# A change to a kernel

A Trainium2 kernel in raw Bass for eight cores. Each change is traced through the code before it is run; then its result is given, and at the end why.

## The inputs

From the reference program:

~~~python
D_MODEL = 1024
BATCH = 1
SEQ = 4096
DEPTH = 1
GRID_W = 64
CTX_LEN = 256
D_MIX = D_MODEL
D_A = D_MIX // 2
D_B = D_MIX - D_A
CHUNK = 128
SGU_GROUPS = 4
SGU_CH = D_A // SGU_GROUPS
NA_HEAD_DIM = 64
NA_HEADS = D_B // NA_HEAD_DIM
WIN_R = 8
WIN_C = 16
D_IN = 3 * D_A + 4 * D_B
BRANCH_WIDTHS = (D_A, D_A, D_A, D_B, D_B, D_B, D_B)
SPLIT_POINTS = tuple(int(s) for s in np.cumsum(BRANCH_WIDTHS)[:-1])
KV_START = 3 * D_A + D_B
KV_END = 3 * D_A + 3 * D_B
EPS = 1e-6
NEG_INF = -1e30
kernel_name = "hybrid_sgu_natten_prefix_block"
_drawn_inputs = setup_inputs
def setup_inputs(seed: int = 0) -> dict:
    key = jax.random.key(seed)
    ks = jax.random.split(key, 16)
    f32 = jnp.float32
    nrm = lambda k, shape: jax.random.normal(k, shape, dtype=f32)
    return {
        "x": nrm(ks[0], (BATCH, SEQ, D_MODEL)),
        "c": nrm(ks[1], (BATCH, D_MODEL)),
        "ctx": nrm(ks[2], (BATCH, CTX_LEN, D_MODEL)),
        "c_ctx": nrm(ks[3], (D_MODEL,)),
        "w_ada": nrm(ks[4], (DEPTH, D_MODEL, 3 * D_MODEL)) * (0.5 * D_MODEL ** -0.5),
        "b_ada": nrm(ks[5], (DEPTH, 3 * D_MODEL)) * 0.02,
        "norm_g": 1.0 + 0.02 * nrm(ks[6], (DEPTH, D_MODEL)),
        "w_in": nrm(ks[7], (DEPTH, D_MODEL, D_IN)) * D_MODEL ** -0.5,
        "sgu_norm_g": 1.0 + 0.02 * nrm(ks[8], (DEPTH, D_A)),
        "w_spatial": nrm(ks[9], (DEPTH, SGU_GROUPS, CHUNK, CHUNK)) * CHUNK ** -0.5,
        "b_spatial": nrm(ks[10], (DEPTH, SGU_GROUPS, CHUNK)) * 0.02,
        "q_norm_g": 1.0 + 0.02 * nrm(ks[11], (DEPTH, NA_HEAD_DIM)),
        "k_norm_g": 1.0 + 0.02 * nrm(ks[12], (DEPTH, NA_HEAD_DIM)),
        "rpb": nrm(ks[13], (DEPTH, NA_HEADS, 2 * WIN_R - 1, 2 * WIN_C - 1)) * 0.02,
        "w_out": nrm(ks[14], (DEPTH, D_MIX, D_MODEL)) * D_MIX ** -0.5,
    }
def setup_inputs(seed=0):
    import zlib
    import numpy as np
    out = dict(_drawn_inputs(seed))
    spreads = {}
    factors = {'ctx': 5.773,
     'b_ada': 6.379,
     'norm_g': 8.0,
     'sgu_norm_g': 8.0,
     'b_spatial': 8.0,
     'q_norm_g': 8.0,
     'k_norm_g': 8.0,
     'rpb': 8.0}
    for name, (base, spread) in spreads.items():
        noise = np.random.default_rng([zlib.crc32(name.encode()), seed]).standard_normal(out[name].shape)
        drawn = base * np.exp(spread * noise) if base else spread * noise
        out[name] = __import__('jax').numpy.asarray(drawn.astype(out[name].dtype))
    for name, factor in factors.items():
        out[name] = (out[name] * factor).astype(out[name].dtype)
    return out
~~~

## The kernel

This version passes the check below. Parts that the changes do not touch are left out, as marked.

~~~python
from contextlib import ExitStack
import numpy as np
import concourse.bass as bass
from concourse import mybir
F32 = mybir.dt.float32
F32R = mybir.dt.float32r
ACT = mybir.ActivationFunctionType
ALU = mybir.AluOpType
AX = mybir.AxisListType
CORES = 8
P = 128
D = 1024
KT = D // P
SEQ, CTX = 4096, 256
DA = 512
GROUPS = 4
H, DH = 8, 64
GW = 64
ROWS = SEQ // GW // CORES
OWN = ROWS * GW
OT = OWN // P
WR, WC = 8, 16
RPR, RPC = 2 * WR - 1, 2 * WC - 1
SLOTS = 2 * ROWS
LT = SLOTS * GW // P
TILES = LT + CTX // P
GR, HC = 4, 32
NG = OWN // P
KR, KC = GR + WR - 1, HC + WC // 2
LAT = KR * KC
KEYS = LAT + CTX
CR = 3
CHUNKS = [(r * KC, min(CR, KR - r) * KC) for r in range(0, KR, CR)] + [(LAT, P), (LAT + P, P)]
LC = len(CHUNKS) - 2
TR = KR + GR - 1
TPAD = HC - WC // 2
TW = RPC + 2 * TPAD + 1
ITEMS = NG * H
EPS = 1e-6
MASKED = 1e30
HIGHEST = 3.0e38
FIRST = OT
# ... lines 43 to 49 stand in the diff
SRING = 4
PARTS = ((0, 0), (0, 1), (1, 0))
V_STORES = 4
NKV, NIN, NW = 2 * KT, 7 * KT, 9 * KT
# ... lines 54 to 60 stand in the diff
COL_BANKS, TOK_BANKS = (0, 1, 2, 3), (4, 5, 6, 7)
B_SCORE = (2, 0)
# ... lines 63 to 68 stand in the diff
def k_bank(t):
    return FIRST_K[t] if t < FIRST else (7 if t % 2 else 5)
# ... lines 71 to 74 left out
    return late.index((t, job)) if (t, job) in late else t - 1 if job == "k" else None
def turn_bank(t):
    return B_TURN[(t + 1) % 3]
def build_program(nc):
# ... lines 79 to 85 left out
    wmod_d = inp("w_mod", [KT, P, 2 * D])
# ... lines 87 to 95 left out
    table_d = nc.dram_tensor("bias_tables", [NG, HC, H * TR, KC], F32, kind="Internal").ap()
    es = ExitStack()
    def sb(name, shape, dt=F32, stack=es):
        return stack.enter_context(nc.sbuf_tensor(name, shape, dt))
    def overlay(name, *stages):
        made, most = [], 0
        for stage in stages:
            with ExitStack() as here:
                made.append([sb(n, s, dt, here) for n, s, dt in stage])
            most = max(most, sum(int(np.prod(s[1:])) for _, s, _ in stage))
        sb(name, [P, most])
        return made
    def sem(name):
        return es.enter_context(nc.semaphore(name))
# ... lines 110 to 113 left out
    cond_tanh, pick = sb("cond_tanh", [P, 2 * KT]), sb("pick", [P, 2])
    gq = sb("gq_scaled", [P, 1])
    a_col, b_col = (sb(n, [P, 2, KT]) for n in ("a_col", "b_col"))
    minus_half, ones = sb("minus_half", [P, 16]), sb("ones", [P, 2])
# ... lines 118 to 121 left out
    bias, mask = [sb(f"bias{i}", [P, KEYS]) for i in range(BRING)], [sb(f"mask{i}", [P, LAT]) for i in range(2)]
    w_a = sb("w_a", [P, KT, 2, DA], F32R)
    raw = [sb(f"w_raw{i}", [P, DA]) for i in range(RAW)]
# ... lines 125 to 145 stand in the diff
        [("x_cols", [P, KT, P], F32), ("hf0", [P, GROUPS * P], F32), ("hf1", [P, GROUPS * P], F32)]
        + [(n, [P, KT, P], F32R) for n in ("s_hi0", "s_hi1", "s_lo0", "s_lo1")]
        + [("v_sb0", [P, DA], F32), ("v_sb1", [P, DA], F32)],
        [("spread_pad", [P, OT * DA], F32), ("gate_cond", [P, D], F32), ("gate_tanh", [P, D], F32),
         ("branch_pad", [P, 2 * OWN], F32), ("w_gate0", [P, D], F32), ("w_gate1", [P, D], F32)],
# ... lines 151 to 169 stand in the diff
    gate_cond_in = sem("gate_cond_in")
    x_in = [sem(f"x_in{i}") for i in range(2)]
    x_first_in = [sem(f"x_first_in{i}") for i in range(KT // 2)]
    wmod_in = [sem(f"w_mod_in{i}") for i in range(3)]
    raw_in = [sem(f"w_raw_in{i}") for i in range(RAW)]
# ... lines 175 to 178 left out
    bias_in = [sem(f"bias_in{i}") for i in range(BRING)]
# ... lines 180 to 183 left out
        sem(n) for n in ("consts_ready", "cond_tanhed", "cond_cleared", "cond_made", "picked", "pick_made"))
    mods_summed, mods_taken, mods_turned, cols_made = (
        sem(n) for n in ("mods_summed", "mods_taken", "mods_turned", "cols_made"))
# ... lines 187 to 195 stand in the diff
    squared, summed, meaned, rooted, qk_normed = (sem("qk_squared"), sem("qk_summed"), sem("qk_meaned"),
# ... lines 197 to 204 left out
    branch_used = sem("branch_used")
    ga_done, ga_tanhed, ga_silued, outa_made, outa_rounded = (
        sem("ga_done"), sem("ga_tanhed"), sem("ga_silued"), sem("outa_made"), sem("outa_rounded"))
    gate_tanhed, gate_cond_ready, gate_used, gate_summed, gate_spread, gate_made = (
        sem(n) for n in ("gate_tanhed", "gate_cond_ready", "gate_used", "gate_summed",
                         "gate_spread", "gate_made"))
# ... lines 211 to 226 left out
    def split_count(n):
# ... lines 228 to 234 stand in the diff
        ks = slice(4 * half, 4 * half + 4)
        return s_hi[t % 2][:, ks], s_lo[t % 2][:, ks]
    def three_products(bank, left, right, first, last):
        nc.tensor.matmul(bank, left[0], right[0], start=first, stop=False)
        nc.tensor.matmul(bank, left[0], right[1], start=False, stop=False)
        return nc.tensor.matmul(bank, left[1], right[0], start=False, stop=last)
    def key_places(t):
        at = SLOT_OF[t] * GW if t < LT else SLOTS * GW + (t - LT) * P
        hi, lo = (k_T[:, part, :, at:at + P] for part in range(2))
        return banks[:, turn_bank(t)].rearrange("p (h c) -> p h c", h=H // 2), hi, lo
    def query_piece(t, row):
        groups, at = slice(t // 2 * 2, t // 2 * 2 + 2), slice(2 * (t % 2) + row, P, GR)
        src = banks[:, TOK_BANKS[t]].rearrange("p (h r b c) -> p h r b c", h=H // 2, r=2, b=2)[:, :, row]
        return src, *(q[:, part, :, groups, at] for part in range(2))
    def group_tokens(ap, g):
        rg, half = divmod(g, 2)
        rows = ap[:, :, rg * GR * GW:(rg + 1) * GR * GW].rearrange("p a (r c) -> p a r c", c=GW)
        return rows[:, :, :, half * HC:(half + 1) * HC]
    with es, nc.Block() as block:
        @block.sync
        def _(sp):
            def load_x(t):
                if t >= FIRST + 2:
                    sp.wait_ge(x_squared, t - FIRST - 1)
                sp.dma_start(x_place(t)[:], x_d[t]).then_inc(x_arrived(t)[0], 16)
            def load_first(i):
                sp.dma_start(x_T[:, 2 * i:2 * i + 2].rearrange("p k c -> p (k c)"), x_first_d[i]
                             ).then_inc(x_first_in[i], 16)
            def load_columns(t):
                if t > FIRST:
                    sp.wait_ge(h_made, h_seq(t, 0))
# ... lines 266 to 273 stand in the diff
                sp.dma_start(raw[n % RAW][:], w_d[n]).then_inc(raw_in[n % RAW], 16)
            def store_v(t):
                sp.wait_ge(v_copied, t + 1)
                for half in range(2):
# ... lines 278 to 292 stand in the diff
            load_x(FIRST + 2)
# ... lines 294 to 296 left out
            for t in range(LATE, TILES):
# ... lines 298 to 303 left out
                if t - LATE < NG:
                    g = t - LATE
                    at = g // 2 * (H * TR * TW) + TPAD + WC - 1 - g % 2 * (WC // 2)
# ... lines 307 to 317 left out
            for b in range(2):
                sp.wait_ge(v_out[b], V_STORES * 16 * LT // 2)
            def load_gate(k):
                if k >= 2:
                    sp.wait_ge(gate_used, k - 1)
                sp.dma_start(w_gate[k % 2][:], wgate_d[k]).then_inc(wgate_in[k % 2], 16)
            def load_values(g, j):
                if g == 0 and j == 0:
# ... lines 326 to 332 stand in the diff
                rows = slice(GR * rg + CR * j, GR * rg + min(CR * (j + 1), KR))
                sp.dma_start(v_win[g % 2][j][0:CHUNKS[j][1], :], v_d[half, rows].rearrange("r c d -> (r c) d")
                             ).then_inc(vwin_in[g % 2][j], 16)
            def load_bias(t):
                if t >= BRING:
                    sp.wait_ge(added, t - BRING + 1)
                g, h = divmod(t, H)
                rows = bass.AP(table_d.tensor, (g * HC * H * TR + h * TR + GR - 1) * KC,
# ... lines 341 to 352 left out
            for n in range(NKV + KT, NIN):
# ... lines 354 to 356 left out
                if n == first_u:
                    sp.wait_ge(table_out, 16 * NG)
# ... lines 359 to 362 left out
                if n == first_u + BRING + 2:
                    load_mask(1)
                if n >= NIN - LC:
# ... lines 366 to 384 stand in the diff
            for n in range(NIN + KT + RAW, NW):
                load_w(n)
            for r in range(2 * OT):
                i, half = divmod(r, 2)
                sp.wait_ge(result_ready, r + 1)
# ... lines 390 to 394 left out
        def _(pool):
# ... lines 396 to 425 left out
            def split_w(n):
                pool.wait_ge(w_hi, n + 1)
                w = w_slot(n)
                nc.gpsimd.tensor_tensor(w[:, 1, :], raw[n % RAW][:], w[:, 0, :].bitcast(F32), ALU.subtract
                                        ).then_inc(w_split_pool, 1)
# ... lines 431 to 438 left out
            def mask_bias(t):
                g, b = t // H, t % BRING
                pool.wait_ge(bias_in[b], 16 * (t // BRING + 1))
# ... lines 442 to 455 stand in the diff
            def spread_rstd(t):
# ... lines 457 to 461 left out
            def tile_product(t, bank, weights, k):
                rows = slice(t * P, (t + 1) * P) if t < OT else slice(0, P)
# ... lines 464 to 466 left out
            def turn_heads(i, bank):
                pe.wait_ge(qk_normed, i + 1)
                for k in range(H // 2):
                    at = slice(k * P, (k + 1) * P)
                    last = nc.tensor.transpose(banks[:, bank, at], qkn[i % 2][:, at], ident[:])
                last.then_inc(turned, 1)
            def turn_keys(t):
# ... lines 474 to 478 left out
                    pe.wait_ge(turned_split, t - 2)
# ... lines 480 to 509 stand in the diff
            for t in range(FIRST):
                last = nc.tensor.transpose(banks[:, B_FIRST, t * P:(t + 1) * P],
                                           x_rstd[:, t:t + 1].to_broadcast([P, P]), ident[:])
            last.then_inc(first_spread, 1)
            turn_mods(0)
            for j in range(KT):
                pe.wait_ge(h_split, j + 1)
# ... lines 517 to 530 stand in the diff
                pe.wait_ge(qk_normed, t - 1 if t >= FIRST + 2 else FIRST_K.index(k_bank(t)) + 1)
                for k in range(KT):
                    last = tile_product(t, k_bank(t), w_a, k)
# ... lines 534 to 609 left out
            def score(u):
                g, pair = divmod(u, PAIRS)
                rg, half = divmod(g, 2)
                if u:
                    pe.wait_ge(added, 2 * u)
                else:
                    pe.wait_ge(ua_gelued, GROUPS)
                    pe.wait_ge(turned_split, TILES + OT)
                    pe.wait_ge(gate_made, 1)
                latent = [k_T[:, part, pair, 0:SLOTS * GW].rearrange("p (r c) -> p r c", c=GW)[
                    :, GR * rg:GR * rg + KR, half * TPAD:half * TPAD + KC] for part in range(2)]
                context = [k_T[:, part, pair, SLOTS * GW:] for part in range(2)]
                for keys, first, size in ((latent, -LAT, LAT), (context, 0, CTX)):
                    for q_part, k_part in PARTS:
                        for parity in range(2):
                            rows = slice(parity * DH, (parity + 1) * DH)
                            at = B_SCORE[parity] * DA + DA + first
                            last = nc.tensor.matmul(bank_pairs[:, at:at + size], q[rows, q_part, pair, g, :],
                                                    keys[k_part][rows], start=(q_part + k_part == 0), stop=(q_part == 1))
                last.then_inc(scored, 1)
            def turn_probs(t):
                pe.wait_ge(exped, t + 1)
                if t == 0:
                    pe.wait_ge(ga_silued, 2)
                else:
                    pe.wait_ge(p_copied_a, t)
                    pe.wait_ge(p_copied_d, t)
                for j, (first, n) in enumerate(CHUNKS):
                    at = B_PT * DA + j * P
                    last = nc.tensor.transpose(bank_pairs[0:n, at:at + P], scores[t % SRING][:, first:first + n], ident[:])
                last.then_inc(p_turned, 1)
# ... lines 641 to 661 left out
            def turn_denominators(g):
# ... lines 663 to 667 left out
                for a in range(GROUPS):
                    at = slice(a * P, (a + 1) * P)
                    last = nc.tensor.transpose(banks[:, B_O[1 - g % 2], at], rden[:, at], ident[:])
                last.then_inc(recip_turned, 1)
            def out_products(i, half, second):
                rows = slice(i * P, (i + 1) * P)
# ... lines 674 to 685 left out
            def between_gates(step):
                if step == 2:
# ... lines 688 to 698 stand in the diff
                if u % PAIRS == 0:
                    turn_denominators(u // PAIRS - 1)
            turn_probs(ITEMS - 2)
            pe.wait_ge(added, ITEMS)
            pe.wait_ge(branch_used, 2 * GROUPS)
# ... lines 704 to 723 left out
        def _(act):
            def round_w(n):
                act.wait_ge(raw_in[n % RAW], 16 * (n // RAW + 1))
                if n >= NKV + KT:
                    before, k = divmod(n - NKV - KT, KT)
                    if k < KT - 1 or n >= NIN + KT:
                        act.wait_ge(w_used, (KT - 1) * before + k + 1)
                    else:
                        act.wait_ge((q_done, gb_done, va_done, ua_done, ga_done)[before], GROUPS)
                elif n >= NKV:
                    act.wait_ge(k_done, TILES)
                nc.scalar.activation(w_slot(n)[:, 0, :], raw[n % RAW][:], ACT.Copy).then_inc(w_hi, 1)
# ... lines 736 to 741 left out
            def take_mods(j):
# ... lines 743 to 758 stand in the diff
                act.wait_ge(cols_made, j + 1)
                nc.scalar.activation(act_hi[:, j, 0:FIRST * P], x_T[:, j], ACT.Identity, scale=a_col[:, 0, j:j + 1],
                                     bias=b_col[:, 0, j:j + 1]).then_inc(h_rounded, 1)
            def round_h(t, half):
# ... lines 763 to 766 left out
                for k in range(4):
                    j, at = 4 * half + k, slice(k * P, (k + 1) * P)
# ... lines 769 to 781 left out
            def copy_v(t):
# ... lines 783 to 785 left out
                nc.scalar.activation(v_sb[t % 2][:] if t < LT else v_ctx[:, t - LT, :], banks[:, v_bank(t)],
                                     ACT.Copy).then_inc(v_copied, 1)
            def round_keys(t):
                act.wait_ge(turned, t + 1)
                src, hi, _ = key_places(t)
                nc.scalar.activation(hi, src, ACT.Identity, scale=cols[:, C_GK:C_GK + 1]).then_inc(turned_hi, 1)
            def round_queries(t):
                act.wait_ge(turned, TILES + t + 1)
                for row in range(2):
# ... lines 795 to 813 stand in the diff
            square_heads(1)
# ... lines 815 to 864 left out
            for t in range(OT):
# ... lines 866 to 872 left out
                for g in range(GROUPS):
                    at = slice(g * P, (g + 1) * P)
# ... lines 875 to 889 left out
            def exp_item(t):
                act.wait_ge(added, t + 1)
                g, h = divmod(t, H)
                if g >= 2 and h == 0:
                    act.wait_ge(recip_ready, g - 1)
                s = t % SRING
                nc.scalar.activation(scores[s][:], scores[s][:], ACT.Exp, scale=-1.0,
                                     bias=least[:, s:s + 1], accum_out=den[:, g % 2, h:h + 1]
# ... lines 898 to 906 stand in the diff
                                     banks[0:rows, B_PT].rearrange("p (j c) -> p j c", j=LC), ACT.Copy
                                     ).then_inc(p_copied_a, 1)
            def tanh_gate(c):
                act.wait_ge(ga_done, c + 1)
                act.wait_ge(branch_used, c + 1)
                nc.scalar.activation(branch[c][:], banks[:, TOK_BANKS[c]], ACT.Tanh, scale=0.5
                                     ).then_inc(ga_tanhed, 1)
            def round_outa(c):
# ... lines 915 to 934 stand in the diff
                    nc.scalar.activation(group_tokens(act_hi[:, 4:8], g), group_tokens(sg_T[:], g), ACT.Copy
                                         ).then_inc(outb_rounded, 1)
            act.wait_ge(outb_made, NG)
# ... lines 938 to 942 left out
        def _(dve):
            def split_w(n):
                dve.wait_ge(w_hi, n + 1)
                w = w_slot(n)
                nc.vector.tensor_tensor(w[:, 1, :], raw[n % RAW][:], w[:, 0, :].bitcast(F32), ALU.subtract
                                        ).then_inc(w_split, 1)
# ... lines 949 to 997 left out
            def split_queries(t):
                dve.wait_ge(turned_hi, TILES + t + 1)
                for row in range(2):
                    src, hi, lo = query_piece(t, row)
                    for b in range(2):
                        last = nc.vector.scalar_tensor_tensor(
                            out=lo[:, :, b], in0=src[:, :, b], scalar=gq[:], in1=hi[:, :, b].bitcast(F32),
# ... lines 1005 to 1027 stand in the diff
                nc.vector.tensor_scalar(hf[j % 2][:], x_T[:, j], a_col[:, 0, j:j + 1], b_col[:, 0, j:j + 1],
                                        ALU.mult, ALU.add).then_inc(h_made, 1)
                dve.wait_ge(h_made, j + 1)
# ... lines 1031 to 1036 stand in the diff
            nc.vector.scalar_tensor_tensor(out=cond_st[:, :, 0:2].rearrange("p k c -> p c k"), in0=halves(cond_tanh[:]),
                                           scalar=1.0, in1=halves(cols[:, C_COND:C_COND + 2 * KT]), op0=ALU.add,
                                           op1=ALU.mult).then_inc(cond_made, 1)
# ... lines 1040 to 1043 left out
            nc.vector.tensor_scalar(pick[:], pick[:], 0.5, None, ALU.mult).then_inc(pick_made, 1)
            dve.wait_ge(cols_in, 16)
# ... lines 1046 to 1065 stand in the diff
            mean_x(FIRST)
            mean_x(FIRST + 1)
# ... lines 1068 to 1188 left out
            def add_bias(t):
                dve.wait_ge(scored, t // 2 + 1)
                dve.wait_ge(bias_ready, t + 1)
                if t == 0:
                    dve.wait_ge(bias_cleared, BRING)
                if t >= SRING:
                    dve.wait_ge(p_turned, t - SRING + 1)
                at, s = B_SCORE[t % 2] * DA + DA - LAT, t % SRING
                nc.vector.tensor_tensor_reduce(
                    out=scores[s][:], in0=bank_pairs[:, at:at + KEYS], in1=bias[t % BRING][:], scale=1.0,
                    scalar=HIGHEST, op0=ALU.add, op1=ALU.min, accum_out=least[:, s:s + 1]
# ... lines 1200 to 1208 stand in the diff
                                      ).then_inc(p_copied_d, 1)
            def silu_gate(c):
                dve.wait_ge(ga_tanhed, c + 1)
                nc.vector.scalar_tensor_tensor(out=branch[c][:], in0=branch[c][:], scalar=1.0,
                                               in1=banks[:, TOK_BANKS[c]], op0=ALU.add, op1=ALU.mult
                                               ).then_inc(ga_silued, 1)
            def split_outa(c):
# ... lines 1216 to 1231 stand in the diff
                    dve.wait_ge(recip_turned, g)
# ... lines 1233 to 1243 left out
            def gate_outputs(g):
# ... lines 1245 to 1247 left out
                nc.vector.tensor_tensor(out, by_group(B_O[g % 2]), out, ALU.mult).then_inc(outb_made, 1)
            def split_outputs(g):
                dve.wait_ge(outb_rounded, g + 1)
# ... lines 1251 to 1264 stand in the diff
                    gate_outputs(t // H - 1)
# ... lines 1266 to 1273 left out
            for r in range(2 * OT):
                i, half = divmod(r, 2)
                at = slice(half * DA, (half + 1) * DA)
# ... lines 1277 to 1289 left out
    rows = SEQ // GW
# ... lines 1291 to 1317 left out
    both = lambda v: np.tile(f(v)[0], 2)[:, None]
# ... lines 1319 to 1322 left out
    w_mod = f(w_ada)[0][:, :2 * D].reshape(KT, P, 2, KT, P).transpose(3, 1, 0, 2, 4).reshape(KT, P, 2 * D)
# ... lines 1324 to 1327 left out
    weights = np.concatenate([np.stack([k_b, v_b], axis=1).reshape(2 * KT, P, DA), q_b, g_b, v_a, u_a, g_a, out])
# ... lines 1329 to 1336 left out
    for core in range(CORES):
        slots = [SLOT_OF[t] + r for t in range(LT) for r in range(2)]
        tiles = x2[[grid_row(core, s) for s in slots]].reshape(LT, P, D)
        rows = np.concatenate([tiles, ctx2])
# ... lines 1341 to 1352 left out
~~~

## The check

Each version is built for the chip and then run in the instruction-level simulator with its race detector on. The run must end, and the outputs must be finite and agree with the reference within bounds. A version can fail by a data race, a semaphore race, a deadlock, NaN or inf, wrong values, a read of memory that it has not written, or a refusal by the build. The simulator fills memory that was never written with NaN and refuses most reads of bytes that still belong to an earlier tile. The race detector takes semaphore waits and drains, with what follows from them, as order. Queue order serves between TensorE's matmuls and transposes, except in the row-tile case below; on another engine it does not order a compute instruction's write after an earlier compute instruction's read, whatever the distance. It also counts as data races, when nothing orders them, two engines on one PSUM bank and 32-partition quadrant, reads included; two matmuls from different row tiles of one tiling mode into one bank and quadrant; and two Pool instructions in which different Q7 cores both read or both write the same 16 partitions, the cores being counted from each operand's start partition. A wait on an engine's compute instruction covers its earlier compute instructions. Most reads of SBUF or PSUM bytes last written under another tensor's name are refused, padding included.

## Change 1, to the kernel above

~~~diff
--- before.py
+++ after.py
@@ -43,7 +43,7 @@
 LATE = FIRST - 1
 RAW = 4
 EARLY_SUMS = 2
-LATE_WEIGHTS = 7
+RAMP = 6
 BRING = 4
 PAIRS = 8 // 2
 PRING = 4
@@ -54,7 +54,7 @@
 C_NORM, C_SHIFT, C_SCALE, C_GATE, C_COND, C_GQ, C_GK, NCOL = (*(i * KT for i in range(5)), 6 * KT, 6 * KT + 1, 6 * KT + 2)
 SLOT_OF = [GR + 2 * i for i in range(OT)] + [0, 2, GR + ROWS, GR + ROWS + 2]
 B_MOD, QUADS = 4, 4
-B_SUMS, B_FIRST = (0, 1, 2, 3), 5
+B_SUMS, B_FIRST = (0, 1, 2, 3), 3
 B_RSTD = 4
 B_TURN = (1, 2, 3)
 FIRST_K, FIRST_V = (7, 5, 0, 1), (6, 2, 3)
@@ -63,6 +63,8 @@
 B_PT, B_O = 4, (6, 7)
 B_OUT = ((2, 3), (0, 1), (4, 5), (6, 7))
 HALF = KT // 2
+GROUPED = ((0,), (1,), (2, 3), (4, 5), (6, 7))
+SUM_AT = {0: 1, 1: 1, 3: 0, 5: 0}
 STEPS = [[(k, c) for c in range(4)] for k in range(HALF)] + [[(k, c) for k in range(HALF, KT)] for c in range(4)]
 QUERY_TURNS = {0: (0, 1), 1: (2,), 3: (3,)}
 POOL_SPLITS = range(NKV + 2 * KT, NKV + 3 * KT)
@@ -125,21 +127,22 @@
     act_hi, act_lo = sb("act_hi", [P, KT, OWN], F32R), sb("act_lo", [P, KT, OWN], F32R)
     v_ctx = sb("v_ctx", [P, CTX // P, DA])
     gate_bc = sb("gate_bc", [P, D])
-    (*w_mod, x_T), (k_T,) = overlay(
-        "at_keys", [(f"w_mod{i}", [P, KT, 2 * P], F32) for i in range(3)] + [("x_T", [P, KT, FIRST * P], F32)],
+    (w_mod, x_T), (k_T,) = overlay(
+        "at_keys", [("mod_blocks", [P, 3, KT, 2 * P], F32), ("x_T", [P, KT, FIRST * P], F32)],
         [("k_T", [P, 2, H // 2, SLOTS * GW + CTX], F32R)])
-    (w_b,), (q, *more_scores), out_bufs = overlay(
+    (w_b,), (q, *more), out_bufs = overlay(
         "at_queries", [("w_b", [P, KT, 2, DA], F32R)],
-        [("q", [P, 2, H // 2, NG, P], F32R)] + [(f"scores{i}", [P, KEYS], F32) for i in range(2, SRING)],
+        [("q", [P, 2, H // 2, NG, P], F32R)] + [(f"scores{i}", [P, KEYS], F32) for i in range(2, SRING)]
+        + [(f"p_T{i}", [P, len(CHUNKS), P], F32) for i in range(2)],
         [(f"x_res{i}", [P, D], F32) for i in range(OT)] + [(f"result{i}", [P, DA], F32) for i in range(4)])
     x_res, result = out_bufs[:OT], out_bufs[OT:]
     x_t, (sg_T,) = overlay("at_silu", [(f"x_t{i}", [P, D], F32) for i in range(2)],
                            [("silu_gT", [P, GROUPS, OWN], F32)])
     (cond_st, *mod_part), (qkn0, qkn1, _, squares), at_scores = overlay(
-        "at_scores", [("cond_st", [P, KT, P // QUADS], F32)] + [(f"mod_part{i}", [P, 2 * P], F32) for i in range(2)],
+        "at_scores", [("cond_st", [P, KT, P // QUADS], F32)] + [(f"mod_part{i}", [P, 4 * P], F32) for i in range(2)],
         [("qkn0", [P, DA], F32), ("qkn1", [P, DA], F32), ("context_pad", [P, D], F32), ("squares", [P, DA], F32)],
         [(f"scores{i}", [P, KEYS], F32) for i in range(2)])
-    qkn, scores = (qkn0, qkn1), (*at_scores, *more_scores)
+    qkn, scores = (qkn0, qkn1), (*at_scores, *more[:2])
     (_, squares_T, rstd_bc), streaming, spreading, gating, attending = overlay(
         "at_stream",
         [("first_pad", [P, 2 * D], F32), ("squares_T", [P, KT, FIRST * P], F32), ("rstd_bc", [P, FIRST * P], F32)],
@@ -151,19 +154,18 @@
         [("v_gate", [P, OT, DA], F32), ("mixed", [P, GROUPS, OWN], F32)]
         + [(f"branch{c}", [P, OWN], F32) for c in range(GROUPS)],
         [(f"v_win{i}", [P, DA], F32) for i in range(LC)]
-        + [("p_T0", [P, len(CHUNKS), P], F32), ("p_T1", [P, len(CHUNKS), P], F32)]
         + [(f"v_win{LC + i}", [P, DA], F32) for i in range(LC)]
-        + [("stream_pad", [P, DA], F32), ("rden", [P, DA], F32)])
+        + [("stream_pad", [P, GROUPS * OWN], F32), ("rden", [P, DA], F32)])
     x_cols, hf0, hf1, s_hi0, s_hi1, s_lo0, s_lo1, v_sb0, v_sb1 = streaming
     hf, s_hi, s_lo, v_sb = (hf0, hf1), (s_hi0, s_hi1), (s_lo0, s_lo1), (v_sb0, v_sb1)
     gate_cond, gate_tanh, w_gate = spreading[1], spreading[2], spreading[4:6]
     v_gate, mixed, branch = gating[0], gating[1], gating[2:]
-    p_T, v_win, rden = attending[LC:LC + 2], (attending[:LC], attending[LC + 2:LC + 2 + LC]), attending[-1]
+    v_win, rden = (attending[:LC], attending[LC:2 * LC]), attending[-1]
     (junk,), (ws_T, bs_bc, sgu_bc), late_p_T = overlay(
         "at_spatial", [("junk", [P, D], F32)],
         [("ws_T", [P, GROUPS, P], F32), ("bs_bc", [P, GROUPS, P], F32), ("sgu_bc", [P, DA], F32)],
         [(f"p_T{i}", [P, len(CHUNKS), P], F32) for i in (2, 3)])
-    p_T = (*late_p_T, *p_T)
+    p_T = (*late_p_T, *more[2:])
     banks = es.enter_context(nc.psum_tensor("banks", [P, 8, DA], F32))
     bank_pairs = banks[:].rearrange("p b c -> p (b c)")
     cols_in, spatial_in = sem("cols_in"), sem("spatial_in")
@@ -187,9 +189,8 @@
     w_hi, w_split, w_split_pool, w_used = sem("w_hi"), sem("w_split"), sem("w_split_pool"), sem("w_used")
     x_squared, x_meaned, x_rooted = sem("x_squared"), sem("x_meaned"), sem("x_rooted")
     columns_in, rstd_spread = sem("x_columns_in"), sem("x_rstd_spread")
-    ones_ready, even_squared, odd_squared, pair_added, first_summed, first_meaned, first_rooted = (
-        sem(n) for n in ("ones_ready", "even_squared", "odd_squared", "pair_added", "first_summed", "first_meaned",
-                         "first_rooted"))
+    ones_ready, first_squared, first_added, first_summed, first_meaned, first_rooted = (
+        sem(n) for n in ("ones_ready", "first_squared", "first_added", "first_summed", "first_meaned", "first_rooted"))
     first_spread, first_taken, x_scaled = sem("first_spread"), sem("first_taken"), sem("x_scaled")
     h_made, h_rounded, h_split = sem("h_made"), sem("h_rounded"), sem("h_split")
     k_done, v_done, q_done = sem("k_done"), sem("v_done"), sem("q_done")
@@ -228,7 +229,12 @@
         if n in POOL_SPLITS:
             return w_split_pool, n - POOL_SPLITS.start + 1
         return w_split, n + 1 - (len(POOL_SPLITS) if n >= POOL_SPLITS.stop else 0)
-    mod_places = banks[:, B_MOD, 2 * P:2 * P + 2], banks[:, B_MOD, 2 * P + 2:2 * P + 4]
+    def group_of(j):
+        return next(i for i, group in enumerate(GROUPED) if j in group)
+    def mod_places(j):
+        at = 4 * GROUPED[group_of(j)].index(j)
+        return banks[:, B_MOD, at:at + 2], banks[:, B_MOD, at + 2:at + 4]
+    late_splits = {RAMP + 2 + 2 * k: NIN + RAW + k for k in range(2 * HALF)}
     def h_seq(t, half):
         return KT + 2 * (t - FIRST) + half
     def h_parts(t, half):
@@ -266,8 +272,8 @@
                 sp.dma_start(x_cols[:], x_cols_d[t - FIRST]).then_inc(columns_in, 16)
             def load_mod(j):
                 if j >= 3:
-                    sp.wait_ge(mods_summed, j - 2)
-                sp.dma_start(w_mod[j % 3][:].rearrange("p k c -> p (k c)"), wmod_d[j]).then_inc(wmod_in[j % 3], 16)
+                    sp.wait_ge(mods_summed, group_of(j - 3) + 1)
+                sp.dma_start(w_mod[:, j % 3].rearrange("p k c -> p (k c)"), wmod_d[j]).then_inc(wmod_in[j % 3], 16)
             def load_w(n):
                 if n >= RAW:
                     sp.wait_ge(*split_count(n - RAW))
@@ -278,15 +284,24 @@
                     for r in range(2):
                         at = r * GW + half * TPAD
                         sp.dma_start(v_d[half, SLOT_OF[t] + r], v_sb[t % 2][at:at + KC, :]).then_inc(v_out[t % 2], 16)
+            for i in range(2):
+                load_first(i)
             sp.dma_start(cols[:], cols_d).then_inc(cols_in, 16)
-            for i in range(KT // 2):
+            for i in range(2, KT // 2):
                 load_first(i)
             load_mod(0)
-            for j in range(KT):
-                load_w(2 * j)
-                load_w(2 * j + 1)
-                if j + 1 < KT:
-                    load_mod(j + 1)
+            for n in range(2):
+                load_w(n)
+            load_mod(1)
+            for n in range(2, 4):
+                load_w(n)
+            load_mod(2)
+            for j in range(3, KT):
+                load_mod(j)
+                load_w(2 * j - 2)
+                load_w(2 * j - 1)
+            for n in range(2 * KT - 2, 2 * KT):
+                load_w(n)
             load_x(FIRST)
             load_columns(FIRST)
             load_x(FIRST + 1)
@@ -326,7 +341,6 @@
                     sp.wait_ge(mix_done, OT)
                 elif g == 1 and j == 0:
                     sp.wait_ge(outa_made, GROUPS)
-                    sp.wait_ge(branch_used, 2 * GROUPS)
                 elif g >= 2:
                     sp.wait_ge(summed_v, PAIRS * (g - 1))
                 rg, half = divmod(g, 2)
@@ -366,19 +380,16 @@
                     load_values(0, n - NIN + LC)
             for n in range(NIN, NIN + BRING):
                 load_w(n)
+            late_loads = {t + BRING + 1: n for t, n in late_splits.items()}
             for t in range(BRING, ITEMS):
                 g, h = divmod(t, H)
                 load_bias(t)
-                if t >= BRING + 2 and t < BRING + 2 + HALF:
-                    load_w(NIN + HALF + t - BRING - 2)
-                if g == 1 and h >= LC:
-                    load_values(1, h - LC)
-                if g >= 2 and h < LC:
+                if t in late_loads:
+                    load_w(late_loads[t])
+                if g and h < LC:
                     load_values(g, h)
                 if h == 2 and 1 < g + 1 < NG:
                     load_mask(g + 1)
-                if 2 * H + LC <= t < 2 * H + LC + RAW:
-                    load_w(NIN + KT + t - 2 * H - LC)
             sp.wait_ge(scored, ITEMS // 2)
             for i in range(OT):
                 sp.dma_start(x_res[i][:], x_d[i]).then_inc(xres_in, 16)
@@ -442,14 +453,20 @@
                 pool.wait_ge(mask_in[g % 2], 16 * (g // 2 + 1))
                 nc.gpsimd.tensor_tensor(bias[b][:, 0:LAT], mask[g % 2][:], bias[b][:, 0:LAT],
                                         ALU.subtract).then_inc(bias_ready, 1)
-            for t in range(BRING):
-                mask_bias(t)
-            for c in range(GROUPS):
+            def mix_gate(c):
                 pool.wait_ge(ga_silued, c + 1)
                 pool.wait_ge(branch_used, GROUPS)
                 nc.gpsimd.tensor_tensor(branch[c][:], branch[c][:], mixed[:, c, :], ALU.mult
                                         ).then_inc(outa_made, 1)
-            for t in range(BRING, ITEMS):
+            for t in range(BRING):
+                mask_bias(t)
+            mix_gate(0)
+            mask_bias(BRING)
+            mask_bias(BRING + 1)
+            for c in range(1, GROUPS):
+                mix_gate(c)
+                mask_bias(BRING + 1 + c)
+            for t in range(BRING + 1 + GROUPS, ITEMS):
                 mask_bias(t)
         @block.tensor
         def _(pe):
@@ -480,30 +497,36 @@
                 turn_heads(t, turn_bank(t))
             pe.wait_ge(ident_ready, 1)
             pe.wait_ge(ones_ready, 1)
-            for i in range(KT // 2):
-                pe.wait_ge(pair_added, i + 1)
-                for t in range(FIRST):
-                    last = nc.tensor.matmul(banks[:, B_SUMS[t], 0:2], squares_T[:, 2 * i, t * P:(t + 1) * P],
-                                            ones[:], start=(i == 0), stop=(i == KT // 2 - 1))
+            pe.wait_ge(first_added, KT - 1)
+            for t in range(FIRST):
+                last = nc.tensor.matmul(banks[:, B_SUMS[t], 0:2], squares_T[:, 0, t * P:(t + 1) * P], ones[:],
+                                        start=True, stop=True)
             last.then_inc(first_summed, 1)
-            def sum_mods(j):
-                if j == 0:
+            def sum_mods(i):
+                group = GROUPED[i]
+                if i == 0:
                     pe.wait_ge(cond_made, 1)
                 else:
-                    pe.wait_ge(cols_made, j)
-                pe.wait_ge(wmod_in[j % 3], 16 * (j // 3 + 1))
+                    pe.wait_ge(cols_made, group[0])
+                for j in group:
+                    pe.wait_ge(wmod_in[j % 3], 16 * (j // 3 + 1))
+                places = sorted(j % 3 for j in group)
+                slots = slice(places[0], places[-1] + 1, max(places[-1] - places[0], 1))
                 for k in range(KT):
                     rows = slice(k % QUADS * (P // QUADS), (k % QUADS + 1) * (P // QUADS))
-                    last = nc.tensor.matmul(banks[rows, B_MOD, 0:2 * P], cond_st[:, k, :], w_mod[j % 3][:, k, :],
-                                            start=(k < QUADS), stop=(k >= KT - QUADS))
+                    last = nc.tensor.matmul(banks[rows, B_MOD, 0:2 * P * len(group)], cond_st[:, k, :],
+                                            w_mod[:, slots, k, :], start=(k < QUADS), stop=(k >= KT - QUADS))
                 last.then_inc(mods_summed, 1)
-            def turn_mods(j):
-                if j == 0:
+            def turn_mods(i):
+                if i == 0:
                     pe.wait_ge(pick_made, 1)
-                pe.wait_ge(mods_taken, j + 1)
-                for s in range(2):
-                    last = nc.tensor.matmul(mod_places[s], mod_part[j % 2][:, s * P:(s + 1) * P], pick[:],
-                                            start=True, stop=True)
+                pe.wait_ge(mods_taken, i + 1)
+                places = sorted(j % 3 for j in GROUPED[i])
+                for j in GROUPED[i]:
+                    for s in range(2):
+                        at = (2 * places.index(j % 3) + s) * P
+                        last = nc.tensor.matmul(mod_places(j)[s], mod_part[i % 2][:, at:at + P], pick[:],
+                                                start=True, stop=True)
                 last.then_inc(mods_turned, 1)
             sum_mods(0)
             pe.wait_ge(first_rooted, 1)
@@ -517,14 +540,14 @@
                 for weights, first_banks, done in ((w_a, FIRST_K, k_done), (w_b, FIRST_V, v_done)):
                     pe.wait_ge(w_split, 2 * j + 1 + int(weights is w_b))
                     for t, bank in enumerate(first_banks):
+                        if weights is w_a and j in SUM_AT:
+                            if t == SUM_AT[j]:
+                                sum_mods(group_of(j + 1))
+                            if t == SUM_AT[j] + 2:
+                                turn_mods(group_of(j + 1))
                         last = tile_product(t, bank, weights, j)
                         if j == KT - 1:
                             last.then_inc(done, 1)
-                        if j + 1 < KT and weights is w_a:
-                            if t == 1:
-                                sum_mods(j + 1)
-                            if t == FIRST - 1:
-                                turn_mods(j + 1)
                     if j == KT - 1 and weights is w_a:
                         spread_rstd(FIRST)
             def keys(t):
@@ -688,11 +711,18 @@
                     spread_gate()
                 if step == 3:
                     score(0)
+                if step == HALF:
+                    score(1)
+                if step == HALF + 2:
+                    turn_probs(0)
+                    score(2)
             block_of_products(NKV + 4 * KT, TOK_BANKS, False, lambda c: pe.wait_ge(mix_biased, c + 1), ga_done,
                               between_gates)
             for u in range(1, ITEMS // 2):
-                score(u)
-                turn_probs(2 * u - 2)
+                if u > 2:
+                    score(u)
+                if u > 1:
+                    turn_probs(2 * u - 2)
                 if u >= 2:
                     sum_values(u - 2)
                 turn_probs(2 * u - 1)
@@ -743,16 +773,16 @@
                 act.wait_ge(mods_summed, j + 1)
                 if j >= 2:
                     act.wait_ge(mods_turned, j - 1)
-                nc.scalar.activation(mod_part[j % 2][:], banks[:, B_MOD, 0:2 * P], ACT.Copy).then_inc(mods_taken, 1)
+                part = slice(0, 2 * P * len(GROUPED[j]))
+                nc.scalar.activation(mod_part[j % 2][:, part], banks[:, B_MOD, part], ACT.Copy).then_inc(mods_taken, 1)
             def tanh_cond():
                 act.wait_ge(cols_in, 16)
                 nc.scalar.activation(cond_tanh[:], cols[:, C_COND:C_COND + 2 * KT], ACT.Tanh, scale=0.5
                                      ).then_inc(cond_tanhed, 1)
-            def square_even(i):
-                act.wait_ge(x_first_in[i], 16)
-                nc.scalar.activation(squares_T[:, 2 * i], x_T[:, 2 * i], ACT.Square).then_inc(even_squared, 1)
+            def square_first(j):
+                act.wait_ge(x_first_in[j // 2], 16)
+                nc.scalar.activation(squares_T[:, j], x_T[:, j], ACT.Square).then_inc(first_squared, 1)
             def take_first():
-                act.wait_ge(first_spread, 1)
                 nc.scalar.activation(rstd_bc[:], banks[:, B_FIRST], ACT.Copy).then_inc(first_taken, 1)
             def round_first_h(j):
                 act.wait_ge(x_scaled, j + 1)
@@ -795,19 +825,22 @@
                     src, hi, _ = query_piece(t, row)
                     last = nc.scalar.activation(hi, src, ACT.Identity, scale=gq[:])
                 last.then_inc(turned_hi, 1)
+            for j in range(HALF):
+                square_first(j)
             tanh_cond()
-            for i in range(KT // 2):
-                square_even(i)
+            for j in range(HALF, KT):
+                square_first(j)
             take_mods(0)
             round_w(0)
-            take_first()
             for j in range(KT):
                 if j:
                     round_w(2 * j)
                 round_first_h(j)
+                if j == 0:
+                    take_first()
                 round_w(2 * j + 1)
-                if j + 1 < KT:
-                    take_mods(j + 1)
+                if j in SUM_AT:
+                    take_mods(group_of(j + 1))
             square_x(FIRST)
             square_x(FIRST + 1)
             square_heads(0)
@@ -898,9 +931,7 @@
                                      ).then_inc(exped, 1)
             def copy_probs(t):
                 act.wait_ge(p_turned, t + 1)
-                if 2 <= t < PRING:
-                    act.wait_ge(outa_made, t)
-                elif t >= PRING:
+                if t >= PRING:
                     act.wait_ge(summed_v, (t - PRING) // 2 + 1)
                 rows = CHUNKS[0][1]
                 nc.scalar.activation(p_T[t % PRING][0:rows, 0:LC, :],
@@ -915,20 +946,29 @@
                 act.wait_ge(outa_made, c + 1)
                 act.wait_ge(ga_done, GROUPS)
                 nc.scalar.activation(act_hi[:, c, :], branch[c][:], ACT.Copy).then_inc(outa_rounded, 1)
-            for k in range(HALF):
-                round_w(n + k)
             for t in range(2):
                 exp_item(t)
-            for c in range(GROUPS):
+            tanh_gate(0)
+            for t in range(2, 4):
+                exp_item(t)
+            for c in range(1, 3):
                 tanh_gate(c)
-            for t in range(2, ITEMS + 2):
+            copy_probs(0)
+            exp_item(4)
+            tanh_gate(3)
+            copy_probs(1)
+            exp_item(5)
+            for t in range(2, RAMP - 2):
+                copy_probs(t)
+            for t in range(RAMP, ITEMS + 2):
                 copy_probs(t - 2)
                 if t < ITEMS:
                     exp_item(t)
-                if t - 2 < GROUPS:
-                    round_outa(t - 2)
-                if 0 <= t - LATE_WEIGHTS < HALF:
-                    round_w(NIN + HALF + t - LATE_WEIGHTS)
+                c, odd = divmod(t - RAMP, 2)
+                if c < GROUPS and not odd:
+                    round_outa(c)
+                if c < 2 * HALF and odd:
+                    round_w(NIN + c)
                 if t >= H + 5 and t % H == 5:
                     g = t // H - 1
                     act.wait_ge(outb_made, g + 1)
@@ -1005,23 +1045,24 @@
                             op0=ALU.mult, op1=ALU.subtract)
                 last.then_inc(turned_split, 1)
             def make_cols(j):
-                dve.wait_ge(mods_turned, j + 1)
-                shift, scale = mod_places
+                dve.wait_ge(mods_turned, group_of(j) + 1)
+                shift, scale = mod_places(j)
                 nc.vector.tensor_scalar(b_col[:, :, j], shift, cols[:, C_SHIFT + j:C_SHIFT + j + 1], None, ALU.add)
                 nc.vector.tensor_scalar(a_col[:, :, j], scale, scale1[:, j:j + 1],
                                         cols[:, C_NORM + j:C_NORM + j + 1], ALU.add, ALU.mult).then_inc(cols_made, 1)
-            def add_squares(i):
-                dve.wait_ge(x_first_in[i], 16)
-                nc.vector.tensor_tensor(squares_T[:, 2 * i + 1], x_T[:, 2 * i + 1], x_T[:, 2 * i + 1], ALU.mult
-                                        ).then_inc(odd_squared, 1)
-                dve.wait_ge(even_squared, i + 1)
-                dve.wait_ge(odd_squared, i + 1)
-                nc.vector.tensor_tensor(squares_T[:, 2 * i], squares_T[:, 2 * i], squares_T[:, 2 * i + 1], ALU.add
-                                        ).then_inc(pair_added, 1)
+            def add_squares(j):
+                if j > 1:
+                    dve.wait_ge(first_added, j - 1)
+                dve.wait_ge(first_squared, j + 1)
+                nc.vector.tensor_tensor(squares_T[:, 0], squares_T[:, 0], squares_T[:, j], ALU.add).then_inc(first_added, 1)
             def scale_x(j):
                 if j == 0:
+                    dve.wait_ge(first_spread, 1)
+                    rows = banks[:, B_FIRST]
+                else:
                     dve.wait_ge(first_taken, 1)
-                nc.vector.tensor_tensor(x_T[:, j], x_T[:, j], rstd_bc[:], ALU.mult).then_inc(x_scaled, 1)
+                    rows = rstd_bc[:]
+                nc.vector.tensor_tensor(x_T[:, j], x_T[:, j], rows, ALU.mult).then_inc(x_scaled, 1)
             def make_first_h(j):
                 dve.wait_ge(x_scaled, j + 1)
                 dve.wait_ge(cols_made, j + 1)
@@ -1031,6 +1072,8 @@
                 dve.wait_ge(h_rounded, j + 1)
                 nc.vector.tensor_tensor(act_lo[:, j, 0:FIRST * P], hf[j % 2][:], act_hi[:, j, 0:FIRST * P].bitcast(F32),
                                         ALU.subtract).then_inc(h_split, 1)
+            for j in range(1, HALF):
+                add_squares(j)
             dve.wait_ge(cond_tanhed, 1)
             dve.wait_ge(cond_cleared, 1)
             halves = lambda ap: ap.rearrange("p (c k) -> p c k", c=2)
@@ -1046,20 +1089,22 @@
             nc.vector.tensor_scalar(scale1[:], cols[:, C_SCALE:C_SCALE + KT], 1.0, None, ALU.add)
             nc.vector.tensor_scalar(gq[:], cols[:, C_GQ:C_GQ + 1], -DH ** -0.5, None, ALU.mult
                                     ).then_inc(consts_ready, 1)
-            for i in range(KT // 2):
-                add_squares(i)
+            for j in range(HALF, KT):
+                add_squares(j)
             dve.wait_ge(first_summed, 1)
             nc.vector.tensor_scalar(x_meansq[:, 0:FIRST], banks[:, B_SUMS[0]:B_SUMS[-1] + 1, 0], 1.0 / D, EPS, ALU.mult, ALU.add
                                     ).then_inc(first_meaned, 1)
+            split_w(0)
             dve.wait_ge(consts_ready, 1)
-            make_cols(0)
-            split_w(0)
             scale_x(0)
             for j in range(KT):
                 if j:
                     split_w(2 * j)
+                if j in (0, 1) or j % 2 == 0:
                     make_cols(j)
                 make_first_h(j)
+                if j > 1 and j % 2 == 0:
+                    make_cols(j + 1)
                 split_w(2 * j + 1)
                 if j + 1 < KT:
                     scale_x(j + 1)
@@ -1200,9 +1245,7 @@
                 ).then_inc(added, 1)
             def copy_probs(t):
                 dve.wait_ge(p_turned, t + 1)
-                if 2 <= t < PRING:
-                    dve.wait_ge(outa_made, t)
-                elif t >= PRING:
+                if t >= PRING:
                     dve.wait_ge(summed_v, (t - PRING) // 2 + 1)
                 nc.vector.tensor_copy(p_T[t % PRING][:, LC:, :],
                                       banks[:, B_PT + 1, 0:CTX].rearrange("p (j c) -> p j c", j=2)
@@ -1216,16 +1259,20 @@
                 dve.wait_ge(outa_rounded, c + 1)
                 nc.vector.tensor_tensor(act_lo[:, c, :], branch[c][:], act_hi[:, c, :].bitcast(F32), ALU.subtract
                                         ).then_inc(branch_used, 1)
-            for k in range(HALF):
-                split_w(n + k)
             for t in range(2):
                 add_bias(t)
-            for c in range(GROUPS):
+            silu_gate(0)
+            for t in range(2, 4):
+                add_bias(t)
+            for c in range(1, 3):
                 silu_gate(c)
-            for t in range(2, 2 + GROUPS):
-                add_bias(t)
-                copy_probs(t - 2)
-                split_outa(t - 2)
+            copy_probs(0)
+            add_bias(4)
+            copy_probs(1)
+            add_bias(5)
+            silu_gate(3)
+            for t in range(2, RAMP - 2):
+                copy_probs(t)
             def invert(g):
                 dve.wait_ge(exped, H * (g + 1))
                 if g:
@@ -1251,14 +1298,17 @@
                 nc.vector.tensor_tensor(group_tokens(act_lo[:, 4:8], g), group_tokens(sg_T[:], g),
                                         group_tokens(act_hi[:, 4:8], g).bitcast(F32), ALU.subtract
                                         ).then_inc(outb_split, 1)
-            for t in range(2 + GROUPS, ITEMS + 2):
+            for t in range(RAMP, ITEMS + 2):
                 if t < ITEMS:
                     add_bias(t)
                 if t % H == 0:
                     invert(t // H - 1)
                 copy_probs(t - 2)
-                if 1 <= t - LATE_WEIGHTS <= HALF:
-                    split_w(NIN + HALF + t - LATE_WEIGHTS - 1)
+                c, odd = divmod(t - RAMP - 1, 2)
+                if 0 <= c < GROUPS and not odd:
+                    split_outa(c)
+                if t - RAMP >= 2 and c < 2 * HALF and odd:
+                    split_w(NIN + c)
                 if t >= H + 2 and t % H == 2:
                     scale_gate(t // H - 1)
                 if t >= H + 4 and t % H == 4:
~~~

### Trace

1. Hunks in order.
   - Constants: `RAMP = 6` replaces `LATE_WEIGHTS`; `B_FIRST` 5→3; new `GROUPED`, `SUM_AT`.
   - Overlays: one `mod_blocks` tensor; `mod_part` 256→512 wide; two `p_T` move to `at_queries`; `stream_pad` grows.
   - Semaphores: `first_squared`/`first_added` replace three.
   - Helpers: `group_of`, `mod_places(j)`, `late_splits`.
   - SP: `load_mod` wait, start order, a dropped `branch_used` wait, late weight loads, `load_values(1, h)`.
   - Pool: `mix_gate` interleaved with `mask_bias`.
   - PE: one sum per tile, grouped `sum_mods`/`turn_mods`, `score(1)`, `turn_probs(0)`, `score(2)` inside the gate block.
   - ACT: squares, `take_first` position, probabilities and gates, round order.
   - DVE: chained adds, `scale_x(0)` from PSUM, column order, ramp order, split order.

2. Overlay sizes. KR=11, KC=40, so LAT=440, KEYS=696 and CHUNKS has 4+2 entries. `at_queries`: q 4096, scores 2×696, p_T 2×768 = 7024 words, under w_b's 8192. `at_scores`: 256+2×512 = 1280, under 2560. `mod_blocks` 6144 + x_T 4096 = 10240, equal to k_T. Attending: 2048+2048+2048+512 = 6656, as before, with rden still at 6144. No growth.

3. Squares. ACT writes planes 0..7. DVE `add_squares(1)` waits `first_squared` 2, which covers plane 0; j=2 waits `first_added` 1; j=7 waits 6. The same-engine read-after-write has its semaphore. PE waits `first_added` 7, then does one start/stop matmul per bank. The dropped `x_first_in` wait on DVE follows through ACT's squares, before `scale_x` overwrites x_T.

4. Bank 3 now holds sums, the spread and later the v product. Can DVE and ACT read it together? `scale_x(0)` waits `first_spread` and reads it. ACT's `take_first` comes after `round_first_h(0)`, which waits `x_scaled` 1, so the DVE read is over. Can PE's v product for tile 2 overtake `take_first`? PE waits `w_split` 2; `split_w(1)` waits `w_hi` 2; `round_w(1)` follows `take_first` on ACT, and a wait on it covers the earlier instruction. `scale_x(1)` waits `first_taken`. Ordered throughout.

5. Grouped mod matmuls. Group (2,3): blocks j%3 = 2, 0, places [0,2], slice(0,3,2), 512 output columns, one bank. `turn_mods` uses `places.index`: j=2 gives 1, j=3 gives 0, matching the slice order. Groups (4,5) and (6,7) give slices 1:3 and 0:2. Each partition quadrant gets start at k<4 and accumulates at k≥4; the Trainium skill's PSUM page says clearing is per bank and quadrant, so the four do not disturb each other.

6. The turned columns 0..7 lie on the sums in bank 4. PE waits `mods_taken`, so ACT has read them. Several start=True matmuls clear only bits, and nothing accumulates there afterwards. The next sum waits `cols_made` 1, 2, 4, 6, each the full count of the earlier groups. mod_part reuse: `take_mods(2)` waits `mods_turned` 1, and (3) waits 2. Closed.

7. Is there a cycle in the loads? `load_mod(3)` waits `mods_summed` 1 and precedes w4, so `sum_mods(2)` at PE j=1 finds blocks 2 and 3. `load_mod(4)` waits 2; (5) and (6) wait 3; (7) waits 4. `sum_mods(3)` at j=3 needs block 5, which SP issues after w7, whose wait is `w_split` 4, met in DVE's trip 1. Block 7 comes after w11, needing `w_split` 8; DVE reaches that in trip 3, where `make_cols(3)` was done in trip 2. `sum_mods(4)` at j=5 needs `cols_made` 6 from trip 4, which needs `mods_turned` 4 from PE j=3, t=2. It progresses. DVE columns run 0,1,2,3,4,5,6,7, each once and before its h.

8. Gate ramp. PE: score(0) at step 3, score(1) at step 4 (`added` 2), turn_probs(0) at step 6 (`exped` 1, `ga_silued` 2), score(2) (`added` 4). DVE: add 0,1; silu 0; add 2,3; silu 1,2; copy 0; add 4; copy 1; add 5; silu 3. Add 2 needs `scored` 2, issued at step 4. Silu 1 needs the chunk finished at step 5. Silu 2 needs step 6's products; even if `between_gates(6)` runs first, its waits are already satisfiable. ACT: tanh 2 precedes copy 0, exp 4 needs `added` 5, and tanh 3 needs step 7. `turn_probs(1)` waits both first copies, then `copy_probs(1)` runs. No circle.

9. PSUM there. Turns write banks 4, 5; `ga_silued` 2 covers the readers of gate chunks 0, 1. Sum 0 goes to bank 6 (lines 641 to 661 are left out), but `turn_probs(2)` just before it waits both copies at 2. DVE's copy 1 follows silu 2 and ACT's follows tanh 2. Bank 7 is first rewritten for the denominators, behind `invert(0)`, later than silu 3.

10. Probability buffers. Slots 0, 1 lie over ws_T, bs_bc and sgu_bc; slot 0 is now written while the gate block runs. Every gate chunk's first product waits `mix_biased`, up to 4, before turn_probs(0), so copy 0 follows those reads. Slots 2, 3 lie in dead w_b space past q and scores, off `mixed`, hence the dropped `outa_made` waits. At the end result3 (words 5632..6143) overlaps p_T0. A result needs the last attention outputs rounded, so the last sums have ended. x_res covers only q.

11. `load_values(1, 0)` at t=8 writes over `mixed`, words 2048..4095. It waits `outa_made` 4, which ends Pool's reads. The dropped `branch_used` wait guarded branch bytes, now under `stream_pad` and unwritten. Cycle? Mix 3 needs silu 3, which needs add 5; biases 6 and 7 load on `added` 3 and 4. Pool's order is mask 0–3, mix 0, mask 4,5, mix 1, mask 6, mix 2, mask 7, mix 3, mask 8, then from 9: each mask once.

12. Output weights. ACT rounds NIN+c at t=7+2c; DVE splits at t=8+2c, c=0..7. SP loads NIN+4+k at t=13+2k, after split NIN+k. For c=4 the load is at t=13 and the round at t=15; SP waits only for `added` 10 and split 0 (t=8). Last load: t=27, NIN+11; the tail starts at NIN+12. No gap or double. `split_outa` at t=7, 9, 11, 13 follows the rounds at 6, 8, 10, 12.

13. Copies 2, 3 run before the loop and copy 4 starts at t=6, with no item lost. score(3) needs `added` 6, which add 5 supplies; add 6 needs `p_turned` 3 and `scored` 4, and turn_probs(3) needs only copy 2. The steady rhythm holds to t=33.

14. Weighing: no fault found. The riskiest new access is `take_first` on bank 3 between a DVE read and the v product; `act.wait_ge(x_scaled, j + 1)` and PE's `w_split` 2 wait close it. Left-out lines around the sums and final products leave some doubt. The forecast is that it passes.

Verdict before the run: it passes the check (chance of passing: 84 in 100).

### Result

The version passed the check. It also gave the right result on a Trainium2 chip.

## Why change 1 passed

A near version failed with a data race:

~~~text
PsumBankConflict: PSUM bank conflict (core 0): PE WRITE(banks) and the earlier Activation READ(banks) both use PSUM bank 5, partitions 0-31, and nothing orders them: the earlier instruction is Activation instruction #13 and engine PE is only synchronized with Activation instructions through #12.
Prior Instruction I-2908 : ACT Activation out=[dt.float32@rstd_bc_set:[[512, 128], [1, 512]]] in=[dt.float32@banks_set+2560:[[4096, 128], [1, 512]], 0, 1, 0] func=ActivationFunctionType.Copy  update:S[first_taken]++1
[cut]
~~~

From that version to this one:

~~~diff
--- before.py
+++ after.py
@@ -55,5 +55,5 @@
 SLOT_OF = [GR + 2 * i for i in range(OT)] + [0, 2, GR + ROWS, GR + ROWS + 2]
 B_MOD, QUADS = 4, 4
-B_SUMS, B_FIRST = (0, 1, 2, 3), 5
+B_SUMS, B_FIRST = (0, 1, 2, 3), 3
 B_RSTD = 4
 B_TURN = (1, 2, 3)
~~~

The easiest place to break was `take_first`, the ACT read of `banks[:, B_FIRST]`. This change moved it behind `round_first_h(0)`.

In the near version `B_FIRST` is 5, and `FIRST_K = (7, 5, 0, 1)` gives bank 5 to key tile 1. At j = 0 PE waits `h_split` 1 and `w_split` 1. These lead back to ACT only as far as `h_rounded`. Counting ACT instructions from 1 gives eight squares and one tanh (9), `take_mods(0)` 10, `round_w(0)` 11, `round_first_h(0)` 12 and `take_first` 13. The message says the same: the read of #13 updates `first_taken`, and PE is synchronized only through #12. The PE write is likely key tile 1's first product; the message does not name it.

Before the change, `take_first` stood ahead of the loop, so `h_rounded` covered it.

With `B_FIRST` 3, the next PE writer is value tile 2 (`FIRST_V = (6, 2, 3)`). It waits `w_split` 2. `split_w(1)` waits `w_hi` 2, and `round_w(1)` follows `take_first` on ACT. DVE's direct read in `scale_x(0)` is separated from ACT's by `x_scaled` 1.

The rule, two engines on one PSUM bank and quadrant, stands in the message and the Trainium skill's PSUM page. PE's chain comes from the code.

The trace in hindsight. The forecast was right, and step 4 decided it; step 14 named the same access as the riskiest. The pass and the chip run settle step 14's doubt about the left-out lines for this version.

Two overstatements. Step 13, "turn_probs(3) needs only copy 2": it also waits `exped` 4, which the earlier exp 3 meets. Step 12, "SP waits only for added 10 and split 0": SP's queue also passed `outa_made` 4 before `load_values(1, 0)` at t = 8. Neither makes a cycle.

Step 10 names result3 alone, but result2 (words 5120 to 5631) also overlaps p_T0, which starts at 5488. Its claim about the last outputs, and step 9's about sum 0 in bank 6, rested on left-out lines.

To carry over. When a PSUM read moves later on its engine, find the next writer of that bank and check that its semaphore chain reaches the read itself, and not merely the instruction just before it.
